# A change to a kernel

A Trainium2 kernel in raw Bass. Each change is traced through the code before it is run; then its result is given, and at the end why.

## The inputs

From the reference program:

~~~python
D_MODEL = 1024
BATCH = 1
SEQ = 256
DEPTH = 2
HEAD_DIM = 64
A_HEADS = D_MODEL // 256
A_VDIM = 2 * HEAD_DIM
A_QK_WIDTH = A_HEADS * 2 * HEAD_DIM
A_V_WIDTH = A_HEADS * A_VDIM
B_HEADS = D_MODEL // 128
B_WIDTH = B_HEADS * HEAD_DIM
IN_WIDTH = 2 * A_QK_WIDTH + A_V_WIDTH + 3 * B_WIDTH
MIX_WIDTH = A_V_WIDTH + B_WIDTH
D_FF = 2816
GRID_W = 64
NA_ROWS = 8
NA_COLS = 16
POOL_WINDOWS = (2, 4, 8, 16)
POOL_GROUPS = 4
POOL_GROUP_DIM = D_MODEL // POOL_GROUPS
ROPE_THETA = 10000.0
Q_BLOCK = 128
EPS = 1e-6
N_MOD = 9
N_EVEN = (DEPTH + 1) // 2
N_ODD = DEPTH // 2
NEG_INF = -1e30
kernel_name = "hybrid_diffattn_natten_pool_macaron_adaln"
_drawn_inputs = setup_inputs
def setup_inputs(seed: int = 0) -> dict:
    key = jax.random.key(seed)
    ks = jax.random.split(key, 17)
    def nrm(k, shape, s):
        return jax.random.normal(k, shape, jnp.float32) * s
    return {
        "x": nrm(ks[0], (BATCH, SEQ, D_MODEL), 1.0),
        "c": nrm(ks[1], (BATCH, D_MODEL), 1.0),
        "ada_w": nrm(ks[2], (DEPTH, D_MODEL, N_MOD * D_MODEL), 0.02),
        "ada_b": nrm(ks[3], (DEPTH, N_MOD * D_MODEL), 0.02),
        "norm_g": 1.0 + nrm(ks[4], (DEPTH, 3, D_MODEL), 0.02),
        "ff_w13": nrm(ks[5], (DEPTH, 2, D_MODEL, 2 * D_FF), D_MODEL ** -0.5),
        "ff_w2": nrm(ks[6], (DEPTH, 2, D_FF, D_MODEL), D_FF ** -0.5),
        "w_in": nrm(ks[7], (N_EVEN, D_MODEL, IN_WIDTH), D_MODEL ** -0.5),
        "w_out": nrm(ks[8], (N_EVEN, MIX_WIDTH, D_MODEL), MIX_WIDTH ** -0.5),
        "a_qk_norm": 1.0 + nrm(ks[9], (N_EVEN, 2, HEAD_DIM), 0.02),
        "a_lambda": nrm(ks[10], (N_EVEN, 4, HEAD_DIM), 0.1),
        "a_subln": 1.0 + nrm(ks[11], (N_EVEN, A_VDIM), 0.02),
        "b_qk_norm": 1.0 + nrm(ks[12], (N_EVEN, 2, HEAD_DIM), 0.02),
        "b_rpb": nrm(ks[13], (N_EVEN, B_HEADS, 2 * NA_ROWS - 1, 2 * NA_COLS - 1), 0.1),
        "pool_w": nrm(ks[14], (N_ODD, POOL_GROUPS, POOL_GROUP_DIM, POOL_GROUP_DIM), POOL_GROUP_DIM ** -0.5),
        "pool_b": nrm(ks[15], (N_ODD, D_MODEL), 0.02),
        "pool_scale": 1.0 + nrm(ks[16], (N_ODD, D_MODEL), 0.1),
    }
def setup_inputs(seed=0):
    import zlib
    import numpy as np
    out = dict(_drawn_inputs(seed))
    spreads = {}
    factors = {'norm_g': 5.25,
     'a_qk_norm': 8.0,
     'a_lambda': 4.857,
     'a_subln': 35.273,
     'b_qk_norm': 8.0,
     'b_rpb': 25.105,
     'pool_b': 54.131,
     'pool_scale': 3.188}
    for name, (base, spread) in spreads.items():
        noise = np.random.default_rng([zlib.crc32(name.encode()), seed]).standard_normal(out[name].shape)
        drawn = base * np.exp(spread * noise) if base else spread * noise
        out[name] = __import__('jax').numpy.asarray(drawn.astype(out[name].dtype))
    for name, factor in factors.items():
        out[name] = (out[name] * factor).astype(out[name].dtype)
    return out
~~~

## The kernel

This version passes the check below. Parts that the changes do not touch are left out, as marked.

~~~python
import math
from contextlib import ExitStack
import numpy as np
import concourse.bass as bass
from concourse import mybir
P = 128
D = 1024
SEQ = 256
TT = SEQ // P
KT = D // P
DFF = 2816
NC = DFF // P
NMOD = 9
HD = 64
A_HEADS = 4
B_HEADS = 8
GRID_W = 64
ROWS = SEQ // GRID_W
# ... lines 19 to 28 left out
AX = mybir.AxisListType
FFN_PAIR = [0, 19, 30, 42]
WIN_PAIR, WOUT_PAIR, POOL_PAIR = 11, 17, 41
# ... lines 32 to 34 left out
PAIRS = NC // 2
GATES = [NMOD * (s // 3) + 3 * (s % 3) + 2 for s in range(6)]
MOD_BANK = 6
FFN_MODS = [2, 8, 13]
H32 = [0, 8, 16, 24, 32, 40]
HLO = [0, 8, 24, 32, 40, 48]
RS_AT = [0, 2, 9, 11, 13, 15]
# ... lines 42 to 48 stand in the diff
    return 4 + 2 * ((PAIRS * f + p) % 2)
# ... lines 50 to 56 stand in the diff
    return tp_head(head) + 1
def mirrored(src):
# ... lines 59 to 64 stand in the diff
                  a_lambda, a_subln, b_qk_normT, b_rpb, pool_w, pool_b, pool_scale,
                  rope_cs, pool_avg, identity, exchange, out):
    ctx = ExitStack()
    with ctx:
        def sb(name, shape, dt=F32):
            return ctx.enter_context(nc.sbuf_tensor(name, shape, dt))
        def sem(name):
            return ctx.enter_context(nc.semaphore(name))
# ... lines 73 to 79 left out
        acc = sb("acc", [P, D])
        x = sb("x", [P, TT, D])
        xn = sb("xn", [P, TT, D])
        hT_hi = sb("hT_hi", [P, KT, SEQ], F32R)
        hT_lo = sb("hT_lo", [P, KT, SEQ], F32R)
        gate = sb("gate", [P, D])
        s_buf = sb("s_buf", [P, 2, SEQ])
        u_buf = sb("u_buf", [P, 2, SEQ])
        u_hi = sb("u_hi", [P, 2, SEQ], F32R)
        u_lo = sb("u_lo", [P, 2, SEQ], F32R)
        arena = sb("arena", [P, 12288])
        bias = arena[:, 0:4096].rearrange("p (t h r c) -> p t h r c", t=TT, h=B_HEADS, r=ROWS)
        qkT = arena[:, 4096:6144].rearrange("p (b n) -> p b n", b=8)
        h32 = qkT
        v_sb = arena[:, 6144:8192].rearrange("p (t n) -> p t n", t=TT)
        mix = arena[:, 8192:10240].rearrange("p (t n) -> p t n", t=TT)
        pooled = arena[:, 0:2048].rearrange("p (j n) -> p j n", j=KT)
        avg = arena[:, 2048:4096].rearrange("p (w t n) -> p w t n", w=4, t=TT)
        pool_gate = mix[:, 0, :]
        e_buf = arena[:, 10240:12288].rearrange("p (s t n) -> p s t n", s=4, t=TT)
# ... lines 100 to 105 left out
        ident = sb("ident", [P, P])
# ... lines 107 to 117 left out
        nmx = sb("nmx", [P, 16, TT])
# ... lines 119 to 121 left out
        ps = ctx.enter_context(nc.psum_tensor("ps", [P, 8, 512], F32))
        first_ada = [raw13[:, 2 + m, :].rearrange("p (a n) -> p a n", a=2) for m in range(2)]
        first_ada += [arena[:, c:c + 2 * D].rearrange("p (a n) -> p a n", a=2) for c in (0, 2 * D, 6 * D, 8 * D)]
        def acc_of(g):
            return xn[:, 0, :] if g in (1, 3, 5, 9, 11, 14, 16) else acc[:, :]
        diag_buf = arena[:, 4096:5120]
        ptT = [s_buf, u_buf]
        raw13_in = [sem(f"raw13_in{i}") for i in range(4)]
        raw2_in = [sem(f"raw2_in{i}") for i in range(2)]
        first_in = [sem(f"first_in{i}") for i in range(6)]
        ada_in = [sem(f"ada_in{i}") for i in range(ADA_RING)]
        hi13_done, lo13_done, unit_used = sem("hi13_done"), sem("lo13_done"), sem("unit_used")
        hi2_done, lo2_done, w2_used = sem("hi2_done"), sem("lo2_done"), sem("w2_used")
        y0_done, y1_half = sem("y0_done"), sem("y1_half")
        x_half = sem("x_half")
        silu_done, u_done = sem("silu_done"), sem("u_done")
        uhi_done, ulo_done = sem("uhi_done"), sem("ulo_done")
        ada_used, mod_ps, mod_red, mod_done = sem("ada_used"), sem("mod_ps"), sem("mod_red"), sem("mod_done")
        diag_done, gate_ps, gate_ready = sem("diag_done"), sem("gate_ps"), sem("gate_ready")
        x_tmp, x_done = sem("x_tmp"), sem("x_done")
        ss_done, rstd_tmp, rstd_done, xn_done = sem("ss_done"), sem("rstd_tmp"), sem("rstd_done"), sem("xn_done")
        xT_done, acol_done = sem("xT_done"), sem("acol_done")
        h32_done, hhi_done, hlo_done = sem("h32_done"), sem("hhi_done"), sem("hlo_done")
        ident_in, adab_in = sem("ident_in"), sem("adab_in")
        small_in, x_in_sem, cond_done = sem("small_in"), sem("x_in_sem"), sem("cond_done")
        setup_done, half_set, bias_in, bias_done = sem("setup_done"), sem("half_set"), sem("bias_in"), sem("bias_done")
        lam_done, setup_step = sem("lam_done"), sem("setup_step")
# ... lines 149 to 155 stand in the diff
        osq_done, ored_done, omul_done, mix_done = sem("osq_done"), sem("ored_done"), sem("omul_done"), sem("mix_done")
        pool_in, avg_in, pool_step = sem("pool_in"), sem("avg_in"), sem("pool_step")
        pool_ps, pooled_done, diff_done = sem("pool_ps"), sem("pooled_done"), sem("diff_done")
        out_sem = sem("out_sem")
        def raw13_count(n):
            return 32 * (n // 4 + 1)
        w13_v = [ff_w13[f // 2, f % 2].rearrange("(k p) n -> p k n", p=P) for f in range(4)]
# ... lines 163 to 174 left out
        def _(sp):
            def load_piece(n, srcs):
                if n >= 4:
                    sp.wait_ge(lo13_done, n - 3)
                for m in range(2):
                    rows, cols = srcs[m].shape[1:]
                    c0 = m * rows * cols
                    sp.dma_start(raw13[:, n % 4, c0:c0 + rows * cols].rearrange("p (k c) -> p k c", c=cols), srcs[m]
# ... lines 183 to 193 left out
            def load_wout(v):
                for half in range(2):
                    load_piece(2 * (WOUT_PAIR + v) + half,
# ... lines 197 to 213 left out
            sp.dma_start(ident[:, :], identity).then_inc(ident_in, 16)
# ... lines 215 to 230 left out
            for f in range(4):
# ... lines 232 to 244 left out
                if f == 0:
                    load_win(1)
                    for t in range(TT):
                        for half in range(2):
                            rq = 2 * t + half
                            for rk in range(ROWS):
                                off = (rk - rq + NA_ROWS - 1) * (2 * NA_COLS - 1) + NA_COLS - GRID_W
                                src = bass.AP(tensor=b_rpb.tensor, offset=off,
                                              ap=[[1, GRID_W], [(2 * NA_ROWS - 1) * (2 * NA_COLS - 1), B_HEADS],
                                                  [1, GRID_W]])
                                sp.dma_start(bias[half * 64:half * 64 + 64, t, :, rk, :], src).then_inc(bias_in, 16)
# ... lines 256 to 270 left out
        def _(pool):
# ... lines 272 to 313 left out
            for t in range(TT):
                for half in range(2):
                    rows = slice(half * 64, half * 64 + 64)
                    low = bias[rows, t, :, :, 0:48].rearrange("p h r c -> p (h r) c")
                    high = bias[rows, t, :, :, 16:64].rearrange("p h r c -> p (h r) c")
                    nc.gpsimd.affine_select(out=low, in_=low, compare_op=ALU.is_ge, fill=NEG,
                                            base=NA_COLS // 2 - (GRID_W - 1),
                                            pattern=[[0, 32], [1, 48]], channel_multiplier=1).then_inc(bias_done, 1)
                    step[0] += 1
                    pool.wait_ge(bias_done, step[0])
                    nc.gpsimd.affine_select(out=high, in_=high, compare_op=ALU.is_ge, fill=NEG,
                                            base=NA_COLS // 2 - 1 - NA_COLS + (GRID_W - 1),
                                            pattern=[[0, 32], [-1, 48]], channel_multiplier=-1).then_inc(bias_done, 1)
                    step[0] += 1
                    pool.wait_ge(bias_done, step[0])
# ... lines 329 to 337 left out
            for n, src in enumerate((pool_b, pool_scale)):
                if n == 0:
                    pool.wait_ge(x_done, 2 * TT)
                pool.dma_start(v_sb[:, n, :], row_bcast(src, D)).then_inc(pool_in, 16)
# ... lines 342 to 345 left out
        def _(act):
            def split_hi(n):
                act.wait_ge(raw13_in[n % 4], raw13_count(n))
                if n >= 2:
                    act.wait_ge(unit_used, n - 1)
                src, (hi, _) = unit_src(n)
                nc.scalar.activation(hi, src, ACT.Copy).then_inc(hi13_done, 1)
            def norm_squares(s, halves=0):
                for t in range(TT):
                    if t == 1 and halves:
                        for m in range(2):
# ... lines 357 to 361 left out
                            ins = nc.scalar.activation(xn[:, 1, c], x[:, 1, c], ACT.Square, scale=D ** -0.5,
                                                       accum_out=ss[:, 1 + m:2 + m])
                        ins.then_inc(ss_done, 1)
# ... lines 365 to 399 left out
            def ffn(f):
                Q0, n0 = NC * f, 2 * FFN_PAIR[f]
# ... lines 402 to 436 left out
            split_hi(1)
# ... lines 438 to 440 left out
            def win_evac(w):
                seg = WIN_SEGS[w]
                for t in range(TT):
# ... lines 444 to 453 left out
                    if seg == "qb" and t == 0:
                        act.wait_ge(tp_fill, 4)
                    nc.scalar.activation(dst, ps[:, 4 + t, :], ACT.Copy).then_inc(win_out, 1)
            tp = [0]
            def tp_evac(dst, scale=1.0, mirror=False):
                tp[0] += 1
                act.wait_ge(tp_fill, tp[0])
                src = ps[:, (tp[0] - 1) % 2, :]
                if mirror:
                    src, dst = mirrored(src), dst.rearrange("p (g n) -> p g n", n=GRID_W)
                nc.scalar.activation(dst, src, ACT.Copy, scale=scale).then_inc(tp_out, 1)
            def qk_evac(ab, part):
                if ab == 1 and part == 0:
                    act.wait_ge(bnorm_done, 1)
                    act.wait_ge(score_done, 2 * A_HEADS)
                for b in (2 * part, 2 * part + 1):
                    tp_evac(qkT[:, 2 * b:2 * b + 2, :].rearrange("p b n -> p (b n)"),
                            1.0 if ab == 0 else bnorm[:, part:part + 1], mirror=ab == 1 and part == 0)
            def squares(n):
                act.wait_ge(win_out, (2, 4, 10, 12)[n])
                if n:
                    act.wait_ge(qred_done, n)
                c0 = (n % 2) * 512
                nc.scalar.activation(gate[:, :].rearrange("p (t n) -> p t n", t=TT), xn[:, :, c0:c0 + 512], ACT.Square
# ... lines 478 to 487 stand in the diff
                if k >= 2:
                    act.wait_ge(pv_done, k - 1)
                tp_evac(ptT[k % 2][:, :, :].rearrange("p a n -> p (a n)"))
            n0 = 2 * WIN_PAIR
            for w in range(12):
                h = w - 9
                if w in (8, 9):
# ... lines 495 to 497 left out
                if h >= 1:
                    weights_evac(h - 1)
                if w >= 1:
                    split_hi(n0 + w + 1)
# ... lines 502 to 509 left out
                    squares(2)
                if h >= 0:
                    exps(2 * h)
                    exps(2 * h + 1)
            win_evac(5)
            squares(3)
            weights_evac(2)
            exps(6)
# ... lines 518 to 523 stand in the diff
                nc.scalar.activation(mix[:, t, 0:512], ps[:, 2 + t, :], ACT.Square).then_inc(osq_done, 1)
            def b_output(m):
# ... lines 526 to 542 stand in the diff
            for n in (36, 37, 38):
                split_hi(n)
            norm_squares(2)
            split_hi(39)
            norm_out(2)
            ffn(1)
            norm_squares(3, halves=2)
            norm_out(3)
# ... lines 551 to 554 left out
            for j in range(KT):
                act.wait_ge(pool_ps, j // 2 + 1)
                nc.scalar.activation(pooled[:, j, :], ps[:, POOL_BANK[j // 2], (j % 2) * 256:(j % 2) * 256 + 256],
                                     ACT.Identity, bias=modc[:, g4, j:j + 1], scale=acol[:, 4, j:j + 1]
                                     ).then_inc(pooled_done, 1)
            split_hi(2 * FFN_PAIR[3])
            norm_squares(5)
            split_hi(2 * FFN_PAIR[3] + 1)
# ... lines 563 to 565 left out
        def _(dve):
            V = nc.vector
            def split_lo(n, part=None):
                dve.wait_ge(hi13_done, n + 1)
                src, (hi, lo) = unit_src(n)
                if part is not None:
                    half = src.shape[1] // 2
                    src, hi, lo = (v[:, part * half:(part + 1) * half] for v in (src, hi, lo))
                ins = V.tensor_tensor(lo, src, hi.bitcast(F32), ALU.subtract)
                if part != 0:
                    ins.then_inc(lo13_done, 1)
# ... lines 577 to 591 left out
            def ada_tile(g, j):
# ... lines 593 to 602 left out
                if j == 0:
# ... lines 604 to 609 left out
                    V.tensor_scalar(dst, w, cond[:, 0:1], None, ALU.mult).then_inc(ada_used, 1)
# ... lines 611 to 614 left out
            def mod_out(g, bank=MOD_BANK):
                dve.wait_ge(mod_ps, g + 1)
                V.tensor_reduce(mraw[:, 0, :], ps[:, bank:bank + 2, :].rearrange("p b (k n) -> p (b k) n", n=P),
                                AX.X, ALU.add).then_inc(mod_red, 1)
# ... lines 619 to 621 left out
            def diag(g, k, scale, dst=diag_buf):
                dve.wait_ge(mod_done, g + 1)
                if k >= 1:
                    dve.wait_ge(gate_ps, k)
                for j in range(KT):
                    V.tensor_scalar(dst[:, j * P:(j + 1) * P], ident[:, :], modc[:, g, j:j + 1], scale,
                                    ALU.mult, ALU.mult).then_inc(diag_done, 1)
# ... lines 629 to 654 left out
            def norm_scale(s, tiles=range(TT)):
                for t in tiles:
                    dve.wait_ge(rstd_done, RS_AT[s] + t + 1)
                    V.tensor_scalar(xn[:, t, :], x[:, t, :], rstd[:, t:t + 1], None, ALU.mult).then_inc(xn_done, 1)
            def split_h(j, src=h32, n=2):
                h, hi, lo = (v[:, j:j + n, :].rearrange("p j n -> p (j n)") for v in (src, hT_hi, hT_lo))
                V.tensor_copy(hi, h).then_inc(hhi_done, 1)
                hhi_n[0] += 1
                dve.wait_ge(hhi_done, hhi_n[0])
                V.tensor_tensor(lo, h, hi.bitcast(F32), ALU.subtract).then_inc(hlo_done, n)
# ... lines 665 to 677 left out
            def ffn(f):
                Q0, n0 = NC * f, 2 * FFN_PAIR[f]
                for p in range(PAIRS):
                    last = p == PAIRS - 1
                    tiles = f < 3 and not last
# ... lines 683 to 711 left out
            def mixer_setup():
                V.tensor_scalar(bnorm[:, 0:1], bnorm[:, 0:1], SCALE, None, ALU.mult).then_inc(bnorm_done, 1)
                V.tensor_scalar(gnorm[:, 0, :], gnorm[:, 0, :], SCALE, None, ALU.mult).then_inc(setup_step, 1)
# ... lines 715 to 721 left out
                V.tensor_scalar(subln[:, :], subln[:, :], 1.0 - LAM0, None, ALU.mult).then_inc(setup_step, 1)
                V.tensor_tensor(lamb[:, 0:4:2, :], lamb[:, 0:4:2, :], lamb[:, 1:4:2, :], ALU.mult).then_inc(setup_step, 1)
                dve.wait_ge(setup_step, 7)
                V.tensor_reduce(lam[:, 0:2], lamb[:, 0:4:2, :], AX.X, ALU.add).then_inc(lam_done, 1)
# ... lines 726 to 734 left out
            split_lo(0)
# ... lines 736 to 739 left out
            split_lo(1)
# ... lines 741 to 744 left out
            def qk_sums(n):
                dve.wait_ge(sq_done, n + 1)
                V.tensor_reduce(ss[:, 16 * (n % 2):16 * (n % 2) + 16], gate[:, :].rearrange("p (g d) -> p g d", d=HD),
                                AX.X, ALU.add).then_inc(qred_done, 1)
            def qk_scale(n):
                dve.wait_ge(rstd_done, RS_AT[1] + 2 + n + 1)
                rs = rstd[:, 16 * (n % 2):16 * (n % 2) + 16].rearrange("p (t h) -> p t h", t=TT)
                for t in range(TT):
                    qk = xn[:, t, (n % 2) * 512:(n % 2) * 512 + 512].rearrange("p (h d) -> p h d", d=HD)
                    V.tensor_tensor(qk, qk, rs[:, t, :].unsqueeze(2).to_broadcast([P, 8, HD]), ALU.mult
                                    ).then_inc(qk_done if n >= 2 else qk_step, 1)
            def qk_tables(n, cs):
                dve.wait_ge(qk_step, 6 * n + 2)
                for t in range(TT):
                    qk = xn[:, t, n * 512:n * 512 + 512].rearrange("p (h d) -> p h d", d=HD)
                    V.tensor_tensor(mix[:, cs, t * 512:t * 512 + 512].rearrange("p (h d) -> p h d", d=HD), qk,
                                    rope_g[:, cs, t, n, :].unsqueeze(1).to_broadcast([P, 8, HD]), ALU.mult
                                    ).then_inc(qk_step, 1)
            def qk_rotate(n):
                dve.wait_ge(qk_step, 6 * n + 6)
                qk = xn[:, :, n * 512:n * 512 + 512].rearrange("p t (h d) -> p t h d", d=HD)
                xc, xs = (mix[:, cs, :].rearrange("p (t h d) -> p t h d", t=TT, d=HD) for cs in range(2))
                V.tensor_tensor(qk[:, :, :, 0:32], xc[:, :, :, 0:32], xs[:, :, :, 32:64], ALU.subtract
                                ).then_inc(qk_done, 1)
                V.tensor_tensor(qk[:, :, :, 32:64], xs[:, :, :, 0:32], xc[:, :, :, 32:64], ALU.add
# ... lines 770 to 787 stand in the diff
                dve.wait_ge(erec_done, 2 * h + 1)
                V.tensor_scalar(erec[:, 2 * h + 1, :], erec[:, 2 * h + 1, :], lam[:, 0:1], None, ALU.mult
                                ).then_inc(erec_done, 1)
                dve.wait_ge(erec_done, 2 * h + 2)
                a, b = (2 * h) % 4, (2 * h + 1) % 4
                for t in range(TT):
                    V.tensor_scalar(e_buf[:, b, t, :], e_buf[:, b, t, :], erec[:, 2 * h + 1, t:t + 1], None, ALU.mult
                                    ).then_inc(comb_tmp, 1)
                for t in range(TT):
                    dve.wait_ge(comb_tmp, 2 * h + t + 1)
                    V.scalar_tensor_tensor(e_buf[:, a, t, :], e_buf[:, a, t, :], erec[:, 2 * h, t:t + 1],
                                           e_buf[:, b, t, :], ALU.mult, ALU.add).then_inc(comb_done, 1)
            n0 = 2 * WIN_PAIR
            for w in range(12):
                h = w - 9
                if h >= 0:
                    row_max(2 * h)
                    row_max(2 * h + 1)
# ... lines 806 to 808 left out
                if w >= 1:
                    split_lo(n0 + w + 1)
# ... lines 811 to 813 left out
                if w == 3:
# ... lines 815 to 818 left out
                    V.tensor_scalar(lam[:, 0:1], lam[:, 0:1], -LAM0, None, ALU.add).then_inc(lam_done, 1)
# ... lines 820 to 824 left out
                    mod_out(7)
                    qk_tables(0, 0)
                if w == 6:
                    qk_tables(0, 1)
                    qk_rotate(0)
                if w == 7:
                    qk_scale(1)
# ... lines 832 to 837 stand in the diff
                    qk_scale(2)
            row_max(6)
            row_max(7)
# ... lines 841 to 847 stand in the diff
                                ALU.add).then_inc(ored_done, 1)
            def a_scale(t):
                dve.wait_ge(rstd_done, RS_AT[1] + 2 + 4 + 1)
                m = mix[:, t, 0:512].rearrange("p (h d) -> p h d", d=P)
                V.tensor_tensor(m, ps[:, 2 + t, :].rearrange("p (h d) -> p h d", d=P),
                                rstd[:, 4 * t:4 * t + 4].unsqueeze(2).to_broadcast([P, 4, P]), ALU.mult
                                ).then_inc(omul_done, 1)
                dve.wait_ge(omul_done, t + 1)
                V.tensor_tensor(m, m, subln[:, :].unsqueeze(1).to_broadcast([P, 4, P]), ALU.mult
                                ).then_inc(mix_done, 1)
            def normalise(b):
                u = 2 * A_HEADS + b
                dve.wait_ge(exp_done, 2 * (u + 1))
                V.reciprocal(erec[:, u, :], esum[:, u, :]).then_inc(erec_done, 1)
                dve.wait_ge(erec_done, 2 * A_HEADS + b + 1)
                for t in range(TT):
                    V.tensor_scalar(e_buf[:, u % 4, t, :], e_buf[:, u % 4, t, :], erec[:, u, t:t + 1], None, ALU.mult
                                    ).then_inc(en_done, 1)
            def b_output(m):
                dve.wait_ge(mixb_hi, m + 1)
                hi, lo = (v[:, 4 + 2 * m:6 + 2 * m, :].rearrange("p j (g n) -> p (j g) n", n=GRID_W)
                          for v in (hT_hi, hT_lo))
# ... lines 870 to 887 stand in the diff
                split_lo(n)
            make_acol(2)
            residual(2, unit_used, 2 * WOUT_PAIR + 4)
            norm(2, 2 * FFN_PAIR[1])
            split_lo(2 * FFN_PAIR[1] + 1)
            ffn(1)
            make_acol(3)
# ... lines 895 to 900 left out
            split_lo(2 * POOL_PAIR + 1)
            dve.wait_ge(pool_in, 32)
            dve.wait_ge(gate_ready, 5)
            V.tensor_tensor(gate[:, :], pool_gate, v_sb[:, 1, :], ALU.mult).then_inc(pool_step, 1)
            for j2 in range(KT // 2):
# ... lines 906 to 910 left out
                split_h(2 * j2, pooled)
# ... lines 912 to 915 left out
            split_lo(2 * FFN_PAIR[3] + 1)
# ... lines 917 to 919 left out
        def _(pe):
            mm = nc.tensor.matmul
            def norm(s):
                for t in range(TT):
                    pe.wait_ge(xn_done, 2 * s + t + 1)
                    for j in range(KT):
                        c0 = (j % 2) * 256 + t * P
                        ins = nc.tensor.transpose(ps[:, norm_bank(s, j), c0:c0 + P], xn[:, t, j * P:(j + 1) * P],
                                                  ident[:, :])
                        if t == TT - 1 and j % 2:
                            ins.then_inc(xT_done, 1)
            def three(out, pairs, first, last, shared=False):
                for m, (a, b) in enumerate(pairs):
                    ins = mm(out, a, b, start=first and m == 0, stop=last and m == len(pairs) - 1,
                             skip_group_check=shared)
                return ins
            def w13(f, p, half):
                n = 2 * (FFN_PAIR[f] + p) + half
                pe.wait_ge(lo13_done, n + 1)
                for kk in range(4):
                    k = 4 * half + kk
                    if p == 0:
                        pe.wait_ge(hlo_done, HLO[SUB_OF_FFN[f]] + k + 1)
                    hh, hl = hT_hi[:, k, :], hT_lo[:, k, :]
                    for ab in range(2):
                        for q in range(2):
# ... lines 946 to 948 left out
                            ins = three(dst, ((wh, hh), (wh, hl), (wl, hh)), k == 0 and q == 0, k == KT - 1, shared=True)
                ins.then_inc(unit_used, 1)
            def w2_last(Q):
                p = Q % 2
                uh, ul = u_hi[:, p, P:2 * P], u_lo[:, p, P:2 * P]
                for h in range(2):
                    wh, wl = hi2[:, p, h * 512:h * 512 + 512], lo2[:, p, h * 512:h * 512 + 512]
                    for m, (a, b) in enumerate(((uh, wh), (uh, wl), (ul, wh))):
                        ins = mm(ps[:, 2 + h, :], a, b, start=False, stop=m == 2)
                    ins.then_inc(w2_used if h else y1_half, 1)
            def w2(Q, tiles=range(TT), last=False, done=w2_used):
                first = Q % NC == 0
# ... lines 961 to 963 left out
                for t in tiles:
# ... lines 965 to 969 left out
                    for h in range(2):
                        wh = hi2[:, p, h * 512:h * 512 + 512]
                        ins = mm(ps[:, 2 * t + h, :], ul, wh, start=False, stop=last)
                if done is not None:
                    ins.then_inc(done, 1)
            def mod_sum(g, bank=MOD_BANK):
                pe.wait_ge(ada_used, KT * (g + 1))
                for j in range(KT):
                    c0 = (j % 4) * P
                    ins = nc.tensor.transpose(ps[:, bank + j // 4, c0:c0 + P], acc_of(g)[:, j * P:(j + 1) * P],
                                              ident[:, :])
                ins.then_inc(mod_ps, 1)
            def gate_row(k, bank=MOD_BANK, src=diag_buf):
                pe.wait_ge(diag_done, KT * (k + 1))
                for h in range(2):
                    ins = mm(ps[:, bank + h, :], ones[:, :], src[:, h * 512:h * 512 + 512], start=True, stop=True)
                ins.then_inc(gate_ps, 1)
# ... lines 987 to 1027 left out
            def proj(n, out_of, tiles=range(TT), hs=None, by_k=False, start=False, stop=False, done=True, t0_done=None):
                pe.wait_ge(lo13_done, n + 1)
                order = [(t, kk) for kk in range(4) for t in tiles] if by_k else [(t, kk) for t in tiles for kk in range(4)]
                for t, kk in order:
                    k = 4 * (n % 2) + kk
                    if hs is not None:
                        pe.wait_ge(hlo_done, hs + k + 1)
                    if start and kk == 0 and n % 2 == 0 and n >= 2 * WIN_PAIR + 2 and n < 2 * WOUT_PAIR:
                        pe.wait_ge(win_out, n - 2 * WIN_PAIR - 2 + t + 1)
                    tok = slice(t * P, (t + 1) * P)
                    hh, hl = hT_hi[:, k, tok], hT_lo[:, k, tok]
                    wh, wl = (v[:, n % 2, kk * 512:kk * 512 + 512] for v in (hi13, lo13))
                    ins = three(out_of(t), ((hh, wh), (hh, wl), (hl, wh)), start and kk == 0, stop and kk == 3)
                    if t0_done is not None and kk == 3:
                        ins.then_inc(t0_done, 1)
                        t0_done = None
                if done:
                    ins.then_inc(unit_used, 1)
            def wout_ps(v):
                return lambda t: ps[:, MIX_Y_BANK[t] + v, :]
            tp = [0]
            def tp_bank():
                n = tp[0]
                if n >= 2:
                    pe.wait_ge(tp_out, n - 1)
                tp[0] += 1
                return n % 2
            def qk_transpose(ab, part):
                pe.wait_ge(qk_done, 4 * ab + 2 * part + 2)
                for b2 in (2 * part, 2 * part + 1):
                    bank = tp_bank()
                    for b in range(2):
                        for t in range(TT):
                            blk = 2 * b2 + b
                            ins = nc.tensor.transpose(ps[:, bank, b * 256 + t * P:b * 256 + t * P + P],
                                                      xn[:, t, blk * P:(blk + 1) * P], ident[:, :])
# ... lines 1064 to 1078 stand in the diff
                if k < A_HEADS:
                    pe.wait_ge(comb_done, 2 * (k + 1))
                    slot = (2 * k) % 4
                else:
                    u = 2 * A_HEADS + k - A_HEADS
                    pe.wait_ge(en_done, 2 * (k - A_HEADS + 1))
                    slot = u % 4
                for kt in range(2):
                    for t in range(TT):
                        ins = nc.tensor.transpose(ps[:, bank, kt * 256 + t * P:kt * 256 + t * P + P],
                                                  e_buf[:, slot, t, kt * P:(kt + 1) * P], ident[:, :])
                ins.then_inc(tp_fill, 1)
            def values(k):
                pe.wait_ge(tp_out, tp_head(k) + 1)
                if k == 0:
                    pe.wait_ge(win_out, 6)
                if k == A_HEADS:
                    pe.wait_ge(win_out, 8)
                    pe.wait_ge(omul_done, 2)
                if k < A_HEADS:
                    for t in range(TT):
                        for kt in range(2):
                            ins = mm(ps[:, 2 + t, k * P:(k + 1) * P], ptT[k % 2][:, kt, t * P:(t + 1) * P],
                                     v_sb[:, kt, k * P:(k + 1) * P], start=kt == 0, stop=kt == 1)
                else:
                    b = k - A_HEADS
                    rows = slice((b % 2) * HD, (b % 2) * HD + HD)
                    dst = ps[rows, 2 + b // 4, (b // 2 % 2) * 256:(b // 2 % 2) * 256 + 256]
                    for kt in range(2):
                        ins = mm(dst, v_sb[:, kt, 512 + b * HD:512 + (b + 1) * HD], ptT[k % 2][:, kt, :],
                                 start=kt == 0, stop=kt == 1)
                ins.then_inc(pv_done, 1)
            n0 = 2 * WIN_PAIR
            for w in range(12):
# ... lines 1113 to 1115 left out
                if h >= 0:
                    scores(2 * h, 4)
                    scores(2 * h + 1, 4)
                proj(n0 + w, lambda t: ps[:, 4 + t, :], hs=HLO[1] if w < 2 else None, by_k=w < 2,
# ... lines 1120 to 1124 left out
                if h >= 0:
                    weights_transpose(h)
                if h >= 1:
                    values(h - 1)
            scores(6, 4)
            scores(7, 4)
            values(2)
            qk_transpose(1, 0)
# ... lines 1133 to 1161 stand in the diff
            norm(2)
            ffn(1)
            norm(3)
            pe.wait_ge(mod_red, 13)
            ffn(2)
            norm(4)
            pe.wait_ge(avg_in, 16)
            for j in range(KT):
                for kt in range(TT):
                    t0 = kt * (P - max(WINDOWS) // 2)
                    c0 = (j % 2) * 256
                    ins = mm(ps[:, POOL_BANK[j // 2], c0 + t0:c0 + SEQ], xn[:, kt, j * P:(j + 1) * P],
                             avg[:, j // 2, kt, t0:], start=kt == 0, stop=kt == 1)
                if j % 2:
                    ins.then_inc(pool_ps, 1)
            for g in range(4):
# ... lines 1178 to 1182 left out
                for t in range(TT):
                    mm(ps[:, 2 * t + g // 2, (g % 2) * 256:(g % 2) * 256 + 256], ident[:, :],
                       v_sb[:, 0, g * 256:(g + 1) * 256], start=True, stop=False)
                pe.wait_ge(hlo_done, HLO[4] + 2 * g + 2)
                for t in range(TT):
                    for kk in range(2):
                        k = 2 * g + kk
                        tok = slice(t * P, (t + 1) * P)
# ... lines 1191 to 1193 left out
                        dst = ps[:, 2 * t + g // 2, (g % 2) * 256:(g % 2) * 256 + 256]
                        ins = three(dst, ((hh, wh), (hh, wl), (hl, wh)), False, kk == 1)
                    if g == 3 and t == 0:
                        ins.then_inc(y0_done, 1)
                if g % 2:
                    ins.then_inc(unit_used, 1)
# ... lines 1200 to 1235 left out
~~~

## The check

Each version is built for the chip and then run in the instruction-level simulator with its race detector on. The run must end, and the outputs must be finite and agree with the reference within bounds. A version can fail by a data race, a semaphore race, a deadlock, NaN or inf, wrong values, a read of memory that it has not written, or a refusal by the build. The simulator fills memory that was never written with NaN and refuses most reads of bytes that still belong to an earlier tile.

## Change 1, to the kernel above

~~~diff
--- before.py
+++ after.py
@@ -42,7 +42,7 @@
 POOL_BANK = [2, 3, 6, 7]
 WIN_COLS = [0, 1, 2, 5, 3, 4]
 WIN_SEGS = ("qa", "ka", "va", "vb", "qb", "kb")
-TP_MIX = (16, 18)
+TP_MIX = (18, 19)
 def norm_bank(s, j):
     return ([0, 1, 2, 3], [6, 7, 0, 1], [0, 1, 4, 5], [6, 7, 0, 1], [5, 0, 1, 4], [4, 5, 0, 1])[s][j // 2]
 def pair_bank(f, p):
@@ -50,7 +50,7 @@
 def spare_bank(f, p):
     return 4 + 2 * ((PAIRS * f + p + 1) % 2)
 def tp_head(k):
-    return 4 + k + sum(k >= first for first in (3, 3, 4, 4, 8, 9))
+    return 4 + k + sum(k >= first for first in (3, 3, 4, 4, 10, 10))
 def slot_free(u):
     before = u - 4
     head = before // 2 if before < 2 * A_HEADS else before - 2 * A_HEADS + A_HEADS
@@ -59,6 +59,10 @@
     rows, (step, n) = src.ap[0], src.ap[1]
     return bass.AP(tensor=src.tensor, offset=src.offset + step * (GRID_W - 1),
                    ap=[rows, [step * GRID_W, n // GRID_W], [-step, GRID_W]])
+def score_bank(u):
+    if u < 2 * A_HEADS:
+        return 6 + u % 2
+    return 6 - 2 * (u // 2 % 2) + u % 2
 def row_bcast(src, n):
     return bass.AP(tensor=src.tensor, offset=src.offset, ap=[[0, P], [1, n]])
 def build_program(nc, x_in, c_col, ada_w, ada_bT, norm_gT, ff_w13, ff_w2, w_in, w_out, a_qk_norm,
@@ -149,7 +153,7 @@
         win_out, seg_ps = sem("win_out"), sem("seg_ps")
         sq_done, qred_done, qk_step, qk_done = sem("sq_done"), sem("qred_done"), sem("qk_step"), sem("qk_done")
         tp_fill, tp_out = sem("tp_fill"), sem("tp_out")
-        score_done, nmx_tmp, nmx_done, exp_done = sem("score_done"), sem("nmx_tmp"), sem("nmx_done"), sem("exp_done")
+        score_done, nmx_done, exp_done = sem("score_done"), sem("nmx_done"), sem("exp_done")
         biased = sem("biased")
         bnorm_done, en_done, mixb_hi = sem("bnorm_done"), sem("en_done"), sem("mixb_hi")
         erec_done, comb_tmp, comb_done, pv_done = sem("erec_done"), sem("comb_tmp"), sem("comb_done"), sem("pv_done")
@@ -478,10 +482,10 @@
                                      ).then_inc(sq_done, 1)
             def exps(u):
                 act.wait_ge(nmx_done, u + 1)
-                if 4 <= u < 2 * A_HEADS:
+                if u >= 4 and u < 2 * A_HEADS:
                     act.wait_ge(tp_fill, slot_free(u))
                 for t in range(TT):
-                    src = ps[:, 6 + u % 2, t * 256:t * 256 + 256] if u < 2 * A_HEADS else e_buf[:, u % 4, t, :]
+                    src = ps[:, score_bank(u), t * 256:t * 256 + 256] if u < 2 * A_HEADS else e_buf[:, u % 4, t, :]
                     nc.scalar.activation(e_buf[:, u % 4, t, :], src, ACT.Exp,
                                          bias=nmx[:, u, t:t + 1], accum_out=esum[:, u, t:t + 1]).then_inc(exp_done, 1)
             def weights_evac(k):
@@ -518,6 +522,7 @@
             exps(7)
             qk_evac(1, 0)
             weights_evac(3)
+            split_hi(n0 + 13)
             qk_evac(1, 1)
             act.wait_ge(pv_done, A_HEADS)
             for t in range(TT):
@@ -526,17 +531,20 @@
                 act.wait_ge(pv_done, A_HEADS + 4 * m + 4)
                 nc.scalar.activation(hT_hi[:, 4 + 2 * m:6 + 2 * m, :].rearrange("p j (g n) -> p (j g) n", n=GRID_W),
                                      mirrored(ps[:, 2 + m, :]), ACT.Copy).then_inc(mixb_hi, 1)
-            for b in range(B_HEADS + 2):
-                if b < B_HEADS:
-                    exps(8 + b)
-                if b >= 2:
-                    weights_evac(2 + b)
-                if b == 3:
-                    split_hi(n0 + 13)
-                if b in (5, 6):
-                    tp_evac(gate[:, (b - 5) * 512:(b - 5) * 512 + 512])
-                if b == 8:
-                    b_output(0)
+            for b in range(4):
+                exps(8 + b)
+            for b in (4, 6):
+                weights_evac(b)
+                weights_evac(b + 1)
+                exps(8 + b)
+                exps(9 + b)
+            weights_evac(8)
+            weights_evac(9)
+            for m in range(2):
+                tp_evac(gate[:, m * 512:m * 512 + 512])
+            b_output(0)
+            weights_evac(10)
+            weights_evac(11)
             b_output(1)
             act.wait_ge(hlo_done, HLO[1] + 8 + 4)
             gate_copy(1)
@@ -770,18 +778,17 @@
                                 ).then_inc(qk_done, 1)
             def row_max(u):
                 dve.wait_ge(score_done, u + 1)
-                scores = ps[:, 6 + u % 2, :].rearrange("p (t n) -> p t n", t=TT)
-                if u >= 2 * A_HEADS:
-                    dve.wait_ge(bias_done, 8)
-                    dve.wait_ge(tp_fill, slot_free(u))
-                    V.tensor_tensor(e_buf[:, u % 4, :, :], scores,
-                                    bias[:, :, u - 2 * A_HEADS, :, :].rearrange("p t r c -> p t (r c)"), ALU.add
-                                    ).then_inc(biased, 1)
-                    scores = e_buf[:, u % 4, :, :]
-                    dve.wait_ge(biased, u - 2 * A_HEADS + 1)
-                V.tensor_reduce(nmx[:, u, :], scores, AX.X, ALU.max).then_inc(nmx_tmp, 1)
-                dve.wait_ge(nmx_tmp, u + 1)
-                V.tensor_scalar(nmx[:, u, :], nmx[:, u, :], -1.0, None, ALU.mult).then_inc(nmx_done, 1)
+                V.tensor_reduce(nmx[:, u, :], ps[:, score_bank(u), :].rearrange("p (t n) -> p t n", t=TT), AX.X, ALU.max,
+                                negate=True).then_inc(nmx_done, 1)
+            def biased_max(u):
+                v = u - 2 * A_HEADS
+                dve.wait_ge(score_done, 2 * A_HEADS + v // 2 + 1)
+                dve.wait_ge(bias_done, 8)
+                dve.wait_ge(tp_fill, slot_free(u))
+                V.tensor_tensor(e_buf[:, u % 4, :, :], ps[:, score_bank(u), :].rearrange("p (t n) -> p t n", t=TT),
+                                bias[:, :, v, :, :].rearrange("p t r c -> p t (r c)"), ALU.add).then_inc(biased, 1)
+                dve.wait_ge(biased, v + 1)
+                V.tensor_reduce(nmx[:, u, :], e_buf[:, u % 4, :, :], AX.X, ALU.max, negate=True).then_inc(nmx_done, 1)
             def combine(h):
                 dve.wait_ge(exp_done, 2 * (2 * h + 2))
                 V.reciprocal(erec[:, 2 * h:2 * h + 2, :], esum[:, 2 * h:2 * h + 2, :]).then_inc(erec_done, 1)
@@ -832,6 +839,8 @@
                     qk_tables(1, 0)
                 if h >= 0:
                     combine(h)
+                if w == 9:
+                    diag(GATES[1], 1, 1.0, acc[:, :])
                 if w == 10:
                     qk_sums(2)
                 if w == 11:
@@ -841,7 +850,7 @@
             qk_sums(3)
             combine(3)
             qk_scale(3)
-            diag(GATES[1], 1, 1.0, acc[:, :])
+            split_lo(n0 + 13)
             def a_output(t):
                 dve.wait_ge(osq_done, t + 1)
                 V.tensor_reduce(ss[:, 4 * t:4 * t + 4], mix[:, t, 0:512].rearrange("p (h d) -> p h d", d=P), AX.X,
@@ -870,18 +879,22 @@
                 V.tensor_tensor(lo, mirrored(ps[:, 2 + m, :]), hi.bitcast(F32), ALU.subtract).then_inc(hlo_done, 2)
             a_output(0)
             a_output(1)
-            for b in range(B_HEADS + 1):
-                if b < B_HEADS:
-                    row_max(8 + b)
-                if b >= 1:
-                    normalise(b - 1)
-                if b in (1, 2):
-                    a_scale(b - 1)
-                if b == 4:
-                    split_lo(n0 + 13)
-                if b in (7, 8):
-                    dve.wait_ge(tp_out, TP_MIX[b - 7] + 1)
-                    split_h(2 * (b - 7), gate[:, :].rearrange("p (j n) -> p j n", n=SEQ))
+            for b in range(4):
+                biased_max(8 + b)
+            normalise(0)
+            normalise(1)
+            a_scale(0)
+            a_scale(1)
+            for b in (4, 6):
+                biased_max(8 + b)
+                biased_max(9 + b)
+                normalise(b - 2)
+                normalise(b - 1)
+            normalise(6)
+            normalise(7)
+            for m in range(2):
+                dve.wait_ge(tp_out, TP_MIX[m] + 1)
+                split_h(2 * m, gate[:, :].rearrange("p (j n) -> p j n", n=SEQ))
             b_output(0)
             b_output(1)
             for n in (36, 37):
@@ -1064,15 +1077,27 @@
                     ins.then_inc(tp_fill, 1)
             def scores(u, tp_need):
                 pe.wait_ge(tp_out, tp_need)
-                if 2 <= u < 2 * A_HEADS + 2:
+                if u >= 2:
                     pe.wait_ge(exp_done, 2 * (u - 1))
-                elif u >= 2 * A_HEADS + 2:
-                    pe.wait_ge(biased, u - 2 * A_HEADS - 1)
-                v = u % (2 * A_HEADS)
+                v = u
                 rows = slice((v % 2) * 64, (v % 2) * 64 + 64)
                 for t in range(TT):
-                    ins = mm(ps[:, 6 + u % 2, t * 256:t * 256 + 256], qkT[rows, v // 2, t * P:(t + 1) * P],
+                    ins = mm(ps[:, score_bank(u), t * 256:t * 256 + 256], qkT[rows, v // 2, t * P:(t + 1) * P],
                              qkT[rows, 4 + v // 2, :], start=True, stop=True)
+                ins.then_inc(score_done, 1)
+            def score_pair(m):
+                pe.wait_ge(tp_out, 12)
+                if m == 0:
+                    pe.wait_ge(exp_done, 4 * A_HEADS)
+                elif m == 1:
+                    pe.wait_ge(win_out, 12)
+                else:
+                    pe.wait_ge(biased, 2 * (m - 1))
+                for t in range(TT):
+                    for v in range(2):
+                        rows = slice(v * 64, v * 64 + 64)
+                        ins = mm(ps[:, score_bank(8 + 2 * m + v), t * 256:t * 256 + 256],
+                                 qkT[rows, m, t * P:(t + 1) * P], qkT[rows, 4 + m, :], start=True, stop=True)
                 ins.then_inc(score_done, 1)
             def weights_transpose(k):
                 bank = tp_bank()
@@ -1133,29 +1158,33 @@
             weights_transpose(3)
             values(3)
             qk_transpose(1, 1)
-            for b in range(B_HEADS + 3):
-                if b < B_HEADS:
-                    scores(8 + b, 12)
-                if 2 <= b < B_HEADS + 2:
-                    weights_transpose(2 + b)
-                if b in (5, 6):
+            score_pair(0)
+            score_pair(1)
+            for m in range(4):
+                weights_transpose(4 + 2 * m)
+                weights_transpose(5 + 2 * m)
+                if m < 2:
+                    score_pair(m + 2)
+                if m == 2:
                     pe.wait_ge(mix_done, 2)
-                    bank = tp_bank()
-                    for jj in range(2):
-                        for t in range(TT):
-                            j = 2 * (b - 5) + jj
-                            ins = nc.tensor.transpose(ps[:, bank, jj * 256 + t * P:jj * 256 + t * P + P],
-                                                      mix[:, t, j * P:(j + 1) * P], ident[:, :])
-                    ins.then_inc(tp_fill, 1)
-                if b == 9:
-                    pe.wait_ge(exp_done, 2 * (2 * A_HEADS + B_HEADS))
-                    gate_row(1, src=acc[:, :])
-                    proj(2 * WOUT_PAIR, wout_ps(0), tiles=[0], hs=HLO[1] + 8, start=True, done=False)
-                if b == 10:
-                    pe.wait_ge(hlo_done, HLO[1] + 8 + 6)
-                    proj(2 * WOUT_PAIR, wout_ps(0), tiles=[1], start=True)
-                if b >= 3:
-                    values(1 + b)
+                    for b in range(2):
+                        bank = tp_bank()
+                        for jj in range(2):
+                            for t in range(TT):
+                                j = 2 * b + jj
+                                ins = nc.tensor.transpose(ps[:, bank, jj * 256 + t * P:jj * 256 + t * P + P],
+                                                          mix[:, t, j * P:(j + 1) * P], ident[:, :])
+                        ins.then_inc(tp_fill, 1)
+                if m >= 1:
+                    values(2 + 2 * m)
+                    values(3 + 2 * m)
+            pe.wait_ge(biased, B_HEADS)
+            gate_row(1, src=acc[:, :])
+            proj(2 * WOUT_PAIR, wout_ps(0), tiles=[0], hs=HLO[1] + 8, start=True, done=False)
+            values(10)
+            values(11)
+            pe.wait_ge(hlo_done, HLO[1] + 8 + 6)
+            proj(2 * WOUT_PAIR, wout_ps(0), tiles=[1], start=True)
             proj(2 * WOUT_PAIR + 1, wout_ps(0), hs=HLO[1] + 8, stop=True)
             proj(2 * WOUT_PAIR + 2, wout_ps(1), start=True)
             proj(2 * WOUT_PAIR + 3, wout_ps(1), stop=True, t0_done=y0_done)
~~~

### Trace

1. The diff, in order.
- `TP_MIX` becomes (18, 19) and `tp_head` gets thresholds (3,3,4,4,10,10): indices into `tp_fill`/`tp_out`.
- `score_bank(u)` is new: it picks PSUM banks 4 to 7.
- `nmx_tmp` is dropped.
- `exps` reads `ps[:, score_bank(u)]` for u < 8.
- ACT: `split_hi(n0 + 13)` moves up, and the B loop is regrouped in pairs.
- DVE: `row_max` uses `negate=True`, and `biased_max` is new. `diag` into `acc` moves to w == 9, `split_lo(n0 + 13)` moves up, and the B loop is regrouped.
- PE: `scores` handles u < 8 only, and `score_pair(m)` is new. The B loop is regrouped: weight transposes, mix transposes, `values`, `gate_row`, `proj`.

2. Transpose numbering, by PE order. A's q/k take indices 0 to 3. Weights 0, 1, 2 take 4, 5, 6. `qk_transpose(1, 0)` takes 7, 8, weights 3 takes 9, and `qk_transpose(1, 1)` takes 10, 11. Weights 4 to 9 then take 12 to 17, the mix blocks 18 and 19, and weights 10, 11 take 20, 21. `tp_head(3)` = 4+3+2 = 9, `tp_head(4)` = 12, `tp_head(9)` = 17, `tp_head(10)` = 4+10+6 = 20. `TP_MIX` matches 18, 19. ACT evacuates 4,5,6,7,8,9,mix,mix,10,11 in the same order, so the numbering agrees.

3. Score banks. u = 8, 9 give 6, 7; u = 10, 11 give 6-2 = 4 and 5; 12, 13 give 6, 7; 14, 15 give 4, 5. Can `score_pair` overwrite unread scores? Pair 0 waits `exp_done` 16, so all eight A units have been read. Pair 1 waits `win_out` 12, the last projection evacuation of banks 4 and 5. Pair 2 waits `biased` 2 and pair 3 waits `biased` 4, each covering that bank pair's previous readers. Within a pair, v = 0 and v = 1 are different row tiles. The Trainium skill (PSUM page) says two row tiles must not write one bank at once; here each v keeps its own bank. This closes.

4. `score_done`: units 0 to 7 give 8, and pair m gives 9+m. `biased_max(8)` waits 8+0+1 = 9, `biased_max(11)` waits 10, `biased_max(15)` waits 12. Each pair increments on its last matmul, and the skill's TensorE page states that matmuls complete in program order. The counts agree.

5. e_buf slots. `slot_free(8)`: before 4, head 2, value 7. `slot_free(11)`: head 3, value 10. `slot_free(12)`: before 8, head 4, value 13. `slot_free(15)`: head 7, value 16. Each is the fill after the PE has read the weights of the head that last used that slot. Does the first DVE group stall? 10 is reached by `weights_transpose(3)`, before `score_pair(0)`. Closed.

6. `negate=True` on a max reduce should give the negated maximum that the removed `tensor_scalar` by -1.0 produced. `nmx_done` still rises once per unit. The builder's own handling is not printed. `nmx_tmp` has no remaining use in the printed lines.

7. `diag` at w == 9: it needs `mod_done` 6 and `gate_ps` 1. `mod_out(7)` at w == 5 waited `mod_ps` 8, so the PE had already read group 7 out of `acc`. Group 8 belongs to a later FFN by `FFN_MODS`. Left-out lines hold the ada schedule; the printed ones show no conflict.

8. Early split of unit 35: `split_hi(35)` waits `unit_used` 34, reached after unit 33's `proj`, which shares slot 1. It sits after `weights_evac(3)`, whose producer needs `comb_done` 8 from `combine(3)`, ahead of `split_lo(35)` on DVE. No cycle arises there.

9. PE loop trips against ACT. The rules are: `tp_bank` at index n waits `tp_out` n-1; `weights_evac(k)` waits `pv_done` k-1 before its `tp_evac`; `values(k)` raises `pv_done` to k+1. Entering the loop, values 0 to 3 are done, so `pv_done` = 4.
 - m = 0: weights 4 (index 12, waits `tp_out` 11) and 5 (index 13, waits 12), then pair 2. ACT evacuates 4 (`pv_done` 3) and 5 (`pv_done` 4), so `tp_out` = 14.
 - m = 1: weights 6 (waits `tp_out` 13) and 7 (waits 14), pair 3, then `values(4)` and `values(5)`; `pv_done` = 6. `en_done` 6 and 8 come from `normalise(2)` and `normalise(3)`, which follow exps 10 and 11, issued already. ACT evacuates 6 (needs 5) and 7 (needs 6); `tp_out` = 16.
 - m = 2: weights 8 (index 16, waits 15) and 9 (index 17, waits 16), both met. Next is `if m == 2`, with its two `tp_bank()` calls. The first has n = 18 and waits `tp_out` 17.

10. Can `tp_out` reach 17? The seventeenth evacuation is index 16, `weights_evac(8)`. It runs `act.wait_ge(pv_done, k - 1)`, that is 7, to keep `ptT[0]` intact for `values(6)`. `pv_done` = 7 needs `values(6)`. In trip m = 2 that call is `values(2 + 2 * m)` under `if m >= 1`, which comes after the mix block on the same PE queue. The PE waits for ACT's evacuation of weights 8; ACT waits for `values(6)`, queued behind the PE's wait.

11. Does something else release either side? `pv_done` is incremented only at the end of `values`, and `tp_out` only in `tp_evac`. ACT's mix evacuations stand after `weights_evac(8)` and `(9)`, so they cannot raise `tp_out` first. DVE can finish `normalise(7)` but touches neither semaphore. Could step 9 have undercounted `values`? The w loop gives 0 and 1 (h = 1, 2), and the straight lines give 2 and 3; trip m = 1 gives 4 and 5. The sum is 6, so the shortfall of one is real.

12. Contrast with the old order: mix block 0 was index 16 and waited `tp_out` 15, the evacuation of weights 6, needing only `values(4)`, issued two trips earlier. The second, index 18, waited 17, the evacuation of mix block 0, which has no `pv_done` wait. The new order moved weights 8 into that place.

13. Remaining places, briefly. `gate_row` on banks 6 and 7 waits `biased` 8, after every DVE read of those scores. B exps read e_buf, not PSUM. `b_output(0)` waits `pv_done` 8, which is `values(7)`, and sits behind the same stall.

14. Weighing: the bank, slot and score counts hold. The cycle between PE index 18 and `weights_evac(8)` depends on no timing and is met on every schedule, before any output is written. The expected result is a deadlock in the B-head section.

Verdict before the run: it deadlocks (chance of passing: 2 in 100).

### Result

The version deadlocked.

~~~text
DeadlockException: Deadlock detected!
simulate(): machine quiescent with 42 timeline(s) still parked — deadlock:
  core 0 I-1383: parked on SemWait { wait: SyncWait { sync_type: semaphore, id: 176, ant_name: Some("pv_done"), wait_mode: sem_ge_imm, wait_value: Some(7), wait_reg: None }, receive_overhead_ns: 4 }
  core 0 I-238: parked on SemWait { wait: SyncWait { sync_type: semaphore, id: 117, ant_name: Some("lo13_done"), wait_mode: sem_ge_imm, wait_value: Some(37), wait_reg: None }, receive_overhead_ns: 0 }
  core 0 I-2895: parked on SemWait { wait: SyncWait { sync_type: semaphore, id: 165, ant_name: Some("tp_out"), wait_mode: sem_ge_imm, wait_value: Some(19), wait_reg: None }, receive_overhead_ns: 7 }
  core 0 I-5954: parked on SemWait { wait: SyncWait { sync_type: semaphore, id: 165, ant_name: Some("tp_out"), wait_mode: sem_ge_imm, wait_value: Some(17), wait_reg: None }, receive_overhead_ns: 29 }
[cut]
~~~

## Trying a fix

Steps 9 to 11 found it: `pv_done` 7 is ACT's wait in `weights_evac(8)`, and `tp_out` 17 is the PE's at index 18. `tp_out` 19 fits DVE's `TP_MIX[0] + 1`, downstream. `values(6)` and `values(7)` must precede the mix transposes; the message is cut.

~~~diff
--- before.py
+++ after.py
@@ -1166,4 +1166,7 @@
                 if m < 2:
                     score_pair(m + 2)
+                if m >= 1:
+                    values(2 + 2 * m)
+                    values(3 + 2 * m)
                 if m == 2:
                     pe.wait_ge(mix_done, 2)
@@ -1176,7 +1179,4 @@
                                                           mix[:, t, j * P:(j + 1) * P], ident[:, :])
                         ins.then_inc(tp_fill, 1)
-                if m >= 1:
-                    values(2 + 2 * m)
-                    values(3 + 2 * m)
             pe.wait_ge(biased, B_HEADS)
             gate_row(1, src=acc[:, :])
~~~

`values(6)` and `values(7)` need `tp_out` 15 and 16, already reachable. They raise `pv_done` to 8, which frees the evacuations of weights 8 and 9 and so indices 18 and 19. The fill order, and thus `TP_MIX`, stays. Weights 10 and 11 then follow the mix evacuations. What remains is a race that the stall hid, in the early `diag` into `acc` or in the output banks behind the left-out `MIX_Y_BANK`; printed waits make it unlikely. Chance of passing: 88 in 100.

The patched version passed the check.

The run confirms that the deadlock is gone and that no second fault shows in the simulator; the patched version was not run on a chip. The patch cures the cycle and gives up only the place of the mix transposes ahead of `values(6)` and `values(7)`. The try's "must precede the mix transposes" is too strong for `values(7)`: the first block's wait needs `values(6)` alone, so `values(7)` could also stand between the two blocks.

## Why change 1 failed

The rule comes from the code and the message: each of the two waits has the increment it lacks queued behind the other wait, so no timing releases either. Before the change the mix blocks waited only for evacuations whose own `pv_done` need was met earlier on the PE queue, or that had none. A chip would hang as well (not run): the Trainium skill's page on debugging hangs lists unsatisfiable semaphore waits as a cause.

The trace in hindsight. The verdict before the run was right, and by the real cause. Steps 9 to 11 decided it and hold, and the message shows both of their waits. Step 7 rested on left-out lines for the ada schedule, and step 6 left the builder's handling of `negate=True` open. The patched version keeps both and passes, so the check accepts them, along with the new score banks, `slot_free` values and early split of unit 35; a chip run is not shown. The stall of `b_output(0)` in step 13 was a consequence of the cycle.

To carry over. When a pipelined loop over two engines is reordered, recount for every ring allocation which evacuation it waits for, and check that whatever that evacuation, or a wait ahead of it on its own queue, needs from the allocating engine is issued before the allocation's wait on that engine's queue.
